# A change to a kernel

A Trainium2 kernel in Tile. Each change is traced through the code before it is run; then its result is given, and at the end why.

## The inputs

From the reference program:

~~~python
D_MODEL = 1024
BATCH = 1
SEQ = 1024
DEPTH = 1
DEC_BATCH = 8
DEC_SEQ = 1
PAST_LEN = 8192
PAGE_SIZE = 128
RMS_EPS = 1e-6
SC_DIM = D_MODEL
SC_WIDTH = 3
SSM_D_INNER = 2 * D_MODEL
SSM_HEAD_DIM = 64
SSM_HEADS = SSM_D_INNER // SSM_HEAD_DIM
SSM_STATE = 128
SSM_GROUPS = 4
SSM_CONV = 4
SSM_CHUNK = 128
SSM_CONV_DIM = SSM_D_INNER + 2 * SSM_GROUPS * SSM_STATE
MEM_LEN = 256
ATTN_HEADS = 4
ATTN_HEAD_DIM = D_MODEL // ATTN_HEADS
ATTN_DIM = ATTN_HEADS * ATTN_HEAD_DIM
N_BRANCHES = 3
FFN_HIDDEN = ((8 * D_MODEL // 3 + 255) // 256) * 256
IN_SIZES = (SC_DIM, SC_DIM, SC_DIM, SSM_D_INNER, SSM_CONV_DIM, SSM_HEADS, ATTN_DIM, N_BRANCHES * D_MODEL)
IN_COLS = sum(IN_SIZES)
kernel_name = 'hybrid_gated_conv_ssd_memattn_step'
~~~

The reference program's inputs, by name, type and shape:

~~~text
x_prompt: float32 [1, 1024, 1024]
x_sample: float32 [8, 1, 1024]
mem_prompt: float32 [1, 256, 1024]
cache_mem_k: float32 [1, 8, 256, 4, 256]
cache_mem_v: float32 [1, 8, 256, 4, 256]
state_conv: float32 [1, 8, 2, 1024]
state_ssm_conv: float32 [1, 8, 3, 3072]
state_ssm: float32 [1, 8, 32, 64, 128]
norm_mix_w: float32 [1, 1024]
w_in: float32 [1, 1024, 12320]
sc_conv_w: float32 [1, 3, 1024]
w_sc_out: float32 [1, 1024, 1024]
ssm_conv_w: float32 [1, 4, 3072]
ssm_conv_b: float32 [1, 3072]
ssm_dt_bias: float32 [1, 32]
ssm_a_log: float32 [1, 32]
ssm_d: float32 [1, 32]
ssm_norm_w: float32 [1, 2048]
w_ssm_out: float32 [1, 2048, 1024]
norm_mem_w: float32 [1, 1024]
w_mem_k: float32 [1, 1024, 1024]
w_mem_v: float32 [1, 1024, 1024]
w_attn_o: float32 [1, 1024, 1024]
w_merge_o: float32 [1, 1024, 1024]
norm_ffn_w: float32 [1, 1024]
w_ffn_gate: float32 [1, 1024, 2816]
w_ffn_up: float32 [1, 1024, 2816]
w_ffn_down: float32 [1, 2816, 1024]
norm_final_w: float32 [1024]
~~~

## The kernel

This version passes the check below. Parts that the changes do not touch are left out, as marked.

~~~python
from collections import deque
from contextlib import ExitStack, nullcontext
import concourse.bass as bass
import concourse.tile as tile
from concourse import mybir
from concourse.masks import make_identity
from concourse._compat import with_exitstack
F32 = mybir.dt.float32
F32R = mybir.dt.float32r
AF = mybir.ActivationFunctionType
ALU = mybir.AluOpType
AX = mybir.AxisListType
PSUM = bass.MemoryType.PSUM
DRAM = bass.MemoryType.DRAM
P = 128
D = 1024
T = 1024
NS = 8
TT = T + NS
NCH = 3
CW = TT // NCH
HT = TT // 2
HC = HT // 2
# ... lines 24 to 30 left out
NCK = T // P
MEM = 256
AH = 4
FH = 2816
NF = FH // P
C_SCB, C_SCC, C_SCX, C_Z, C_XBC, C_DT, C_Q, C_G = 0, 1024, 2048, 3072, 5120, 8192, 8224, 9248
@with_exitstack
def tile_kernel(ctx: ExitStack, tc, a, o):
    nc = tc.nc
    V, S, G, PE, SY = nc.vector, nc.scalar, nc.gpsimd, nc.tensor, nc.sync
    def f32(t):
        return t.bitcast(F32)
# ... lines 43 to 48 stand in the diff
    dp = ctx.enter_context(tc.tile_pool(name="scratch", bufs=1, space=DRAM))
    psm = ctx.enter_context(tc.tile_pool(name="psm", bufs=2, space=PSUM))
    mm_stack = ExitStack()
    pmm = [None]
    def mm_ps(name):
        return pmm[0].tile([P, NCH, 512], F32, tag="mm", name=name)
    def sm_ps(name):
        return psm.tile([P, 512], F32, tag="sm", name=name)
    def dram(name, shape):
        return dp.tile(shape, F32, tag=name, name=name)
    def act_tile(part, name, dt=F32R, shape=(P, TT)):
        return ap_.tile(list(shape), dt, tag=part, name=name)
    THIRDS = ((252, 0, 260), (512, 260, 772), (1024, 772, TT))
    def flat(ps):
        return ps.rearrange("p n c -> p (n c)")[:, 252 : 252 + TT]
    def thirds(ps, x):
        f = ps.rearrange("p n c -> p (n c)")
        for at, lo, hi in THIRDS:
            yield f[:, at : at + hi - lo], x[:, lo:hi]
    ident = cp.tile([P, P], F32, tag="ident", name="ident")
# ... lines 69 to 75 stand in the diff
    )
    root = cp.tile([P, 1], F32, tag="root", name="root")
    S.activation(root, ones[:, 0:1], AF.Sqrt)
    prm = cp.tile([P, 208], F32, tag="prm", name="prm")
    PC = {}
    def rsqrt(pool, out, src, n, shape, name):
        v = pool.tile(shape, F32, tag="rs_v" + name, name="rs_v")
        t = pool.tile(shape, F32, tag="rs_t" + name, name="rs_t")
        V.tensor_scalar(v, src, 1.0 / n, EPS, op0=ALU.mult, op1=ALU.add)
        ins = S.activation(t, v, AF.Sqrt)
        V.reciprocal(out, t)
        V.tensor_mul(t, out, out)
        V.scalar_tensor_tensor(t, v, -0.5, t, op0=ALU.mult, op1=ALU.mult)
        V.scalar_tensor_tensor(out, t, 1.5, out, op0=ALU.add, op1=ALU.mult)
        return ins.ins
    def minus_two_roots(v, r, t):
        S.activation(t, v, AF.Ln)
        S.activation(r, t, AF.Exp, scale=-0.5)
        S.activation(t, r, AF.Square)
        V.tensor_mul(t, v, t)
        V.scalar_tensor_tensor(t, t, -3.0, r, op0=ALU.add, op1=ALU.mult)
    prev = {}
    def in_turn(key, ins):
        if key in prev:
            tc.add_manual_dep(
                ins.ins, prev[key].name,
                mybir.DependencyInfo(mybir.DependencyClass.NoSync, mybir.DependencyReason.DATA),
                reason="in_turn",
            )
        prev[key] = ins.ins
    loaded = {}
    def load_raw(src, name):
        raw = wp.tile([P, 1024], F32, tag="raw", name=name + "r")
        if len(src.shape) == 3:
            in_turn("raw", SY.dma_start(raw.rearrange("p (k c) -> p k c", k=src.shape[1]), src))
        else:
            in_turn("raw", SY.dma_start(raw, src))
# ... lines 113 to 124 left out
    def weights(src, name):
        raw = loaded.pop(name, None)
        if raw is None:
            raw = load_raw(src, name)
        hi = wp.tile([P, 1024], F32R, tag="whi", name=name + "h")
        lo = wp.tile([P, 1024], F32R, tag="wlo", name=name + "l")
        in_turn("hi", S.copy(hi, raw))
        in_turn("lo", V.tensor_sub(lo, raw, f32(hi)))
        return hi, lo
    def ev_tile(name, shape=(P, TT + 4), dt=F32):
        return ev.tile(list(shape), dt, tag="ev", name=name)
    def split_act(src, name):
        hi = act_tile("ah", name + "h")
        lo = act_tile("al", name + "l")
        S.copy(hi, src)
        V.tensor_sub(lo, src, f32(hi))
        return hi, lo
    pend = deque()
    def tick():
        if pend:
            f = pend.popleft()
            if f is not None:
                f()
    def flush():
        while pend:
            tick()
    pace = [3, 0.0]
    seam, owed = [], []
    def gemm(w, acts, name, width=P, off=0):
        hi, lo = w
        ps = mm_ps(name)
# ... lines 156 to 160 left out
        for k, (ah, al) in enumerate(acts):
# ... lines 162 to 164 left out
                owed.pop()()
            for _ in range(marks.count(k)):
                tick()
            ks = slice(k * width + off, k * width + off + P)
            for i, (wt, x) in enumerate(((hi, ah), (hi, al), (lo, ah))):
                for po, xc in thirds(ps, x):
                    PE.matmul(po, wt[:, ks], xc, start=(k == 0 and i == 0), stop=(k == nk - 1 and i == 2))
        return ps
    def wblock(w, col):
        return w[:, col : col + P].rearrange("(k p) c -> p k c", p=P)
    HS = [slice(0, HT), slice(HT, TT)]
# ... lines 176 to 184 stand in the diff
        f = hv(ps)
        for lo, hi in HALF:
            yield f[:, lo:hi], x[:, at + lo : at + hi]
    def st_raw(src, name):
        raw = wp.tile([P, 1024], F32, tag="raw", name=name)
        in_turn("raw", SY.dma_start(raw.rearrange("p (k c) -> p k c", k=KD), src))
        return raw
    def st_split(src, name, n=1024):
        hi = wp.tile([P, 1024], F32R, tag="whi", name=name + "h")
        lo = wp.tile([P, 1024], F32R, tag="wlo", name=name + "l")
        in_turn("hi", S.copy(hi[:, :n], src))
        in_turn("lo", V.tensor_sub(lo[:, :n], src, f32(hi)[:, :n]))
        return hi, lo
    def st_ps(tag, name):
        return pst[0].tile([P, 2, 512], F32, tag=tag, name=name)
    def st_prod(forms, ps, w, off, f, start):
        for kt in range(4):
            xh, xl = forms[f][kt]
            ks = slice(off + kt * P, off + (kt + 1) * P)
            for i, (wt, x) in enumerate(((w[0], xh), (w[0], xl), (w[1], xh))):
                for po, xc in halves_of(ps, x):
                    PE.matmul(
                        po, wt[:, ks], xc, start=(start and kt == 0 and i == 0), stop=(kt == 3 and i == 2),
                        skip_group_check=True,
                    )
    def st_early(blocks, forms):
        for first in range(0, len(blocks), 3):
            held = []
            for i, (src1, nm, out, keep) in enumerate(blocks[first : first + 3]):
                wA = st_split(st_raw(src1, f"{nm}Er"), f"{nm}E")
                ps = st_ps(f"m{i}", f"{nm}e")
                o1 = out()
                st_prod(forms, ps, wA, 0, "B11", True)
                S.copy(o1[:, HS[1]], hv(ps))
                held.append((wA, ps, o1, keep))
            for wA, ps, o1, keep in held:
# ... lines 221 to 236 stand in the diff
        return sb
    def st_sums2(*args):
        return st_split(st_adds2(*args), f"{args[3]}T")
    def st_begin(src1, src2, nm, sums):
        raw1, raw2 = st_raw(src1, f"{nm}r1"), st_raw(src2, f"{nm}r2")
        wA = st_split(raw1, f"{nm}A")
        sa = sums(f"{nm}sa")
        V.tensor_add(sa[:, :512], raw2[:, :512], raw2[:, 512:])
        V.tensor_add(sa[:, 512:], sa[:, :512], raw1[:, :512])
        wS = st_split(sa, f"{nm}S")
        return raw1, raw2, sa, wA, wS
    def strassen(src1, src2, forms, nm, sums, outs, early=None, after_t3=None, ready=None, hook=None, add=False, begun=None, mid=None):
        if begun is not None:
# ... lines 250 to 256 stand in the diff
            st_prod(forms, ps, w, off, f, start)
        def put(o, ps):
            if add:
                V.tensor_tensor(o, hv(ps), o, op=ALU.add)
            else:
                S.copy(o, hv(ps))
        o11, o12, o21, o22 = outs()
        if early is None:
            pc = st_ps(tags[2], f"{nm}{tags[2]}")
            if begun is None:
                wA = st_split(raw1, f"{nm}A")
            prod(pa, wA, 0, "B11", True)
        else:
            tick()
        if ready is not None:
            raw1, raw2, sa, wS, wT = ready
        elif early is not None:
            raw1, raw2, sa, wS = st_sums(src1, src2, nm, sums, freed[0])
        else:
            if begun is None:
                sa = sums(f"{nm}sa")
                V.tensor_add(sa[:, :512], raw2[:, :512], raw2[:, 512:])
                V.tensor_add(sa[:, 512:], sa[:, :512], raw1[:, :512])
                wS = st_split(sa, f"{nm}S")
            put(o11, pa)
        if ready is None:
            sb = st_adds2(raw1, raw2, sa, nm, sums)
# ... lines 284 to 287 left out
        prod(pb, wS, 0, "T1", True)
        put(o22, pb)
        prod(pa, wS, 512, "nT2", early is not None)
        if early is None:
            put(o12, pa)
            prod(pc, wA, 512, "B21", True)
            V.tensor_tensor(o11, hv(pc), o11, op=ALU.add)
        else:
            S.copy(o21, o12)
            V.tensor_sub(o22, o22, o12)
            freed[0] = V.tensor_tensor(o12, hv(pa), o12, op=ALU.add).ins
        if mid is not None:
            mid()
        if ready is None:
            wT = st_split(sb, f"{nm}T")
        tick()
        prod(pa, wT, 0, "T3", False)
        if after_t3 is not None:
            after_t3()
        V.tensor_tensor(o22, o22, hv(pa), op=ALU.subtract)
        prod(pb, wT, 512, "B22", False)
        V.tensor_tensor(o12, o12, hv(pb), op=ALU.subtract)
        tick()
        wD = st_split(raw2[:, 512:], f"{nm}D", 512)
        prod(pa, wD, 0, "T4", False)
        if early is not None:
            V.tensor_tensor(o21, hv(pa), o21, op=ALU.add)
            return o21
        return hv(pa)
    def split_to(hi, lo, src, behind=None):
        S.copy(hi, src)
        with nullcontext() if behind is None else tc.issue_after(behind):
            V.tensor_sub(lo, src, f32(hi))
    xT_d = dram("xT_d", [KD, P, TT])
    sc_d = dram("sc_d", [8, P, TT])
    yb_d = dram("yb_d", [16, P, TT])
    at_d = dram("at_d", [8, P, TT])
    gt_d = dram("gt_d", [24, P, TT])
    mg_d = dram("mg_d", [KD, P, TT])
    yr_d = dram("yr_d", [KD, P, TT])
    yg_d = dram("yg_d", [KD, P, TT])
    xs_d = dram("xs_d", [24, P, TT])
    zs_d = dram("zs_d", [16, P, TT])
    r_d = dram("r_d", [1, TT])
    x2_d = dram("x2_d", [KD, P, TT])
# ... lines 333 to 338 stand in the diff
    ac_d = dram("ac_d", [GROUPS, NCK, HPG, P])
    ea_d = dram("ea_d", [GROUPS, NCK, HPG, P])
# ... lines 341 to 349 stand in the diff
    ch_stack = ExitStack()
    ch = ch_stack.enter_context(tc.tile_pool(name="ch", bufs=1))
    h_sc = ch.tile([P, 8, 16], F32, tag="h_sc", name="h_sc")
    h_xc = ch.tile([P, 24, 24], F32, tag="h_xc", name="h_xc")
    xn = [(act_tile("ah", f"xnh{k}"), act_tile("al", f"xnl{k}")) for k in range(KD)]
    xw = [act_tile(("ah", "al")[k % 2], f"xw{k}", F32) for k in range(KD)]
    with tc.tile_pool(name="p0", bufs=1) as p0, tc.tile_pool(name="pop", bufs=1, space=PSUM) as pop:
        ps_b0, ps_c0 = (
            [pop.tile([P, 512], F32, tag=f"{n}{i}", name=f"ps_{n}{i}") for i in range(3)] for n in ("B", "C")
        )
        xin = []
        def load_x(i):
            t = ev_tile(f"x{i}", (P, D)) if i < 5 else p0.tile([P, D], F32, tag=f"x{i}", name=f"x{i}")
            SY.dma_start(t, a["x_prompt"][0, i * P : (i + 1) * P, :])
            xin.append(t)
        for i in range(2):
            load_x(i)
        for col, name in ((16 * P, "wB0"), (20 * P, "wC0")):
            loaded[name] = load_raw(wblock(w_in, C_XBC + col), name)
        w_dt = load_raw(wblock(w_in, C_DT), "wdt")
        for i in range(2, NCK):
            load_x(i)
        xs_sb = p0.tile([NS, D], F32, tag="xs", name="xs_sb")
# ... lines 373 to 376 left out
        ps = sm_ps("ps_mix")
# ... lines 378 to 381 left out
        at = 0
        for key, src, n in (
            ("mem", a["norm_mem_w"], 8),
            ("ffn", a["norm_ffn_w"], 8),
# ... lines 386 to 389 left out
        ):
# ... lines 391 to 395 left out
            done = 0
# ... lines 397 to 418 left out
        def part(g):
# ... lines 420 to 424 left out
        def to_xn(g, k, ps):
            hi, lo = xn[k]
# ... lines 427 to 473 left out
        def first_weights(ins, cast):
# ... lines 475 to 477 left out
                hi = wp.tile([P, 1024], F32R, tag="whi", name=name + "h")
# ... lines 479 to 481 left out
            for raw, hi in ws:
                lo = wp.tile([P, 1024], F32R, tag="wlo", name="wl")
                with tc.issue_after(ins):
                    in_turn("lo", V.tensor_sub(lo, raw, f32(hi)))
                yield hi, lo
        def first_products(g, k):
            c, n = part(g), parts[g][1]
            ah, al = xn[k]
            ks = slice(k * P, (k + 1) * P)
            for ps, (wh, wl) in ((ps_b0, w_b0), (ps_c0, w_c0)):
                bank, at_c = places[g]
                po = ps[bank][:, at_c : at_c + n]
# ... lines 494 to 537 left out
        for u, ps in zip(firsts, (ps_b0, ps_c0)):
# ... lines 539 to 545 left out
        for u, ps in zip(firsts, (ps_b0, ps_c0)):
# ... lines 547 to 552 left out
        ps = sm_ps(f"ps_h{nr}_{q0}")
# ... lines 554 to 574 left out
        ps = sm_ps("ps_dtT")
# ... lines 576 to 589 left out
        V.tensor_scalar(mx, x0, 0.0, None, op0=ALU.max)
        V.scalar_tensor_tensor(u, x0, -1.0, x0, op0=ALU.mult, op1=ALU.min)
        S.activation(u, u, AF.Exp)
        V.tensor_scalar(z, u, 2.0, None, op0=ALU.add)
# ... lines 594 to 599 left out
        V.scalar_tensor_tensor(q, q, 1.0, z, op0=ALU.add, op1=ALU.mult)
        V.scalar_tensor_tensor(dt_flat, q, 2.0, mx, op0=ALU.mult, op1=ALU.add)
# ... lines 602 to 608 left out
        ps = sm_ps("ps_ac")
# ... lines 610 to 624 left out
        for half in range(2):
# ... lines 626 to 635 left out
    def dt_sample():
# ... lines 637 to 642 left out
        ps = sm_ps("ps_ex")
        for i in range(4):
            exs = pd_.tile([NS, 1024], F32, tag="wide", bufs=2, name=f"exs{i}")
            val = dtT[:NS, 8, :] if i < 2 else esm
            hv = val[:, (i % 2) * 16 : (i % 2) * 16 + 16]
# ... lines 648 to 658 left out
    def conv(acc, u, hist, key, ct, nt, taps, bias):
        w = [par(key, j * nt + ct) for j in range(taps)]
        hv = hist[:, ct, :].rearrange("p (b j) -> p b j", j=taps - 1)
# ... lines 662 to 673 left out
    def sc_pairs(ct):
        accs = []
        for i in (ct, ct + 1):
# ... lines 677 to 681 left out
            pa = strassen(
# ... lines 683 to 694 left out
        pend.extend([steps.popleft() for _ in range(2)])
# ... lines 696 to 698 left out
        pa = strassen(
# ... lines 700 to 726 left out
    def xbc_pair(c1, c2, after_t3=None):
# ... lines 728 to 731 left out
        pa = strassen(
# ... lines 733 to 739 left out
        ps = proj(C_Z + i * P, f"z{i}")
# ... lines 741 to 743 left out
    def plain_pair(col, dst, i, nm, func, hook=None, after_t3=None):
# ... lines 745 to 748 left out
        pa = strassen(
# ... lines 750 to 764 left out
    def sp_tile(shape, tag, name, bufs=2, at="ssd"):
        return pool[at].tile(shape, F32, tag=tag, bufs=bufs, name=name)
    def bc_rows():
        ps = sm_ps("psbc")
# ... lines 769 to 782 left out
        samp[p] = act_tile(("ah", "al")[p % 2], f"st{p}", F32), samp["r"]
# ... lines 784 to 820 left out
        pend.extend([steps.popleft() for _ in range(n)])
        pair()
        assert not pend
    def ssd_pieces(g, xg, bcg, hold):
# ... lines 825 to 827 left out
        live = {}
# ... lines 829 to 874 left out
        def second(c):
# ... lines 876 to 881 left out
            if c > 0:
                po = sm_ps("po" + nm)
# ... lines 884 to 889 left out
            py = sm_ps("py" + nm)
# ... lines 891 to 900 left out
        def third(c):
# ... lines 902 to 908 left out
            else:
                s_new = state["next"]
                ins = V.tensor_tensor(s_new, pss, s_new, op=ALU.add)
# ... lines 912 to 962 left out
        zs = act_tile(("ah", "al")[t % 2], f"zs{g}{t}", F32)
# ... lines 964 to 984 left out
    def group_norm(g, xg, hold):
# ... lines 986 to 1004 left out
        def scale(ts):
# ... lines 1006 to 1013 left out
        for half in range(2):
# ... lines 1015 to 1021 left out
    pfx = pa_stack.enter_context(tc.tile_pool(name="xfx", bufs=3, side="right"))
# ... lines 1023 to 1032 left out
    def fx_tile(part, name, shape):
        return pfx.tile(list(shape), F32R, tag=part, name=name)
# ... lines 1035 to 1039 left out
        for kt in (k0, k0 + 1):
            split_to(*xforms[f][kt], raw(kt))
    def make_forms():
        for k0 in (0, 2):
            for kt in (k0, k0 + 1):
                b11, b12, _, _ = halves(kt)
                V.tensor_sub(b11, b12, b11)
            split_form("T1", k0, fx_tile, lambda kt: halves(kt)[0])
        for k0 in (0, 2):
            for kt in (k0, k0 + 1):
                b11, b12, _, b22 = halves(kt)
                V.tensor_sub(raw3[kt // 2][:, HS[kt % 2]], b22, b12)
                V.tensor_sub(b22, b11, b22)
            split_form("nT2", k0, fx_tile if k0 == 0 else act_tile, lambda kt: halves(kt)[3])
    def make_forms4():
        for k0 in (0, 2):
            for kt in (k0, k0 + 1):
                _, _, b21, b22 = halves(kt)
                V.scalar_tensor_tensor(b21, b22, -1.0, b21, op0=ALU.mult, op1=ALU.subtract)
            split_form("T4", k0, act_tile, lambda kt: halves(kt)[2])
    def again(rb):
        ts = []
        for kt in range(4):
            if kt % 2 == 0:
                ts.append(ev_tile(f"again{kt}"))
            b12 = ts[-1][:, HS[kt % 2]]
# ... lines 1066 to 1087 left out
        ps = sm_ps(f"ps_mt{m}{half}")
# ... lines 1089 to 1092 left out
    def mem_split(m, half, ps):
        hi, lo = memT[m]
# ... lines 1095 to 1104 left out
        for half in range(2):
            mem_split(m, half, pss[half])
    pss_kv = []
    def kv_block(j, q):
# ... lines 1109 to 1115 left out
        for k2 in range(2):
            k = q * 2 + k2
            ks = slice(k2 * 512, (k2 + 1) * 512)
# ... lines 1119 to 1140 left out
        for kt in range(4):
# ... lines 1142 to 1146 left out
    st_stack = ExitStack()
    pst[0] = st_stack.enter_context(tc.tile_pool(name="pst1", bufs=1, space=PSUM))
# ... lines 1149 to 1188 left out
    def load_group(g):
        xg, bcg, _ = groups[g]
        for i, part in ((16, "ah"), (20, "al")):
# ... lines 1192 to 1195 left out
            t = act_tile(("ah", "al")[i % 2], f"x{g}{i}", F32)
# ... lines 1197 to 1202 left out
        for kt in range(4):
# ... lines 1204 to 1210 left out
        pool[name] = ssd.enter_context(tc.tile_pool(name=name, bufs=2, side="right"))
# ... lines 1212 to 1236 left out
        nm = f"{i}{m}"
# ... lines 1238 to 1247 left out
        ps = gemm(weights(wblock(w, m * P), f"wo{nm}"), acts, f"po{nm}")
# ... lines 1249 to 1262 left out
    for i, (src, w) in enumerate(ins[:3]):
# ... lines 1264 to 1281 left out
        pend.append(lambda g=g, hold=hold: [z_load(g, t, hold) for t in range(2)])
# ... lines 1283 to 1300 left out
        ps = sm_ps(f"pcs{w}_{q}")
# ... lines 1302 to 1308 left out
        states.append(lambda q=q: conv_state(tail_xc, q, 11, o["p_xconv"][0, 0], o["s_xconv"][0, :, 2, :], 3))
    att_stack = ExitStack()
    at = att_stack.enter_context(tc.tile_pool(name="att", bufs=2))
    if True:
# ... lines 1313 to 1408 left out
        slot = [None]
# ... lines 1410 to 1417 left out
        def a_scores(h, l2):
# ... lines 1419 to 1421 left out
            for i in range(2):
                ls = slice((l2 * 2 + i) * P, (l2 * 2 + i + 1) * P)
                po = ps[:, i * MEM : (i + 1) * MEM]
# ... lines 1425 to 1435 left out
                heads[h][1] = [(act_tile("ah", f"pTh{h}{m}"), act_tile("al", f"pTl{h}{m}")) for m in range(2)]
# ... lines 1437 to 1449 left out
        def a_out(h, dk):
            ot = ev_tile(f"ot{h}{dk}")
            ds = slice(h * 256 + dk * P, h * 256 + (dk + 1) * P)
            for n in range(2):
# ... lines 1454 to 1460 left out
                S.copy(ot[:, c], ps)
            S.dma_start(at_d[2 * h + dk, :, :T], ot[:, :T])
# ... lines 1463 to 1466 left out
        for h in range(AH):
            for l2 in range(LAG + 4):
                late = [(a_probs, h, l2 - LAG)] if l2 >= LAG else []
                pieces.append(late + ([(a_scores, h, l2)] if l2 < 4 else []))
            if h + 1 < AH:
                pieces.append([(a_load, h + 1)])
            pieces.append([(a_out, h, 0)])
            pieces.append([(a_out, h, 1)])
            if h == 1:
                pieces.extend([[], [], [], []])
        at_ = 2
        for b in range(NS):
            for fs in (
                [(s_query, b), (s_keys, b, 0)], [(s_keys, b, 1)], [(s_scores, b, 0)], [(s_scores, b, 1)]
            ):
                pieces[at_].extend(fs)
# ... lines 1483 to 1485 left out
        for b in range(NS):
            late += [[(s_out, b)], [(states[b],)] if b < 4 else []]
        late += [[], [(s_back,)]]
        pieces.extend([] for _ in range(at_ + len(late) - len(pieces)))
        for i, fs in enumerate(late):
            pieces[at_ + i].extend(fs)
        def run(fs):
            for f, *args in fs:
                f(*args)
        pend.extend(lambda fs=fs: run(fs) for fs in pieces)
        pace[:] = len(pend) / (len(outs) - 1.4) + 1e-6, 0.0
        while pend:
# ... lines 1498 to 1503 stand in the diff
        while len(outs) > 1:
            run_next(outs)
    def big(name):
        return ph2.tile([P, TT], F32, tag="big", bufs=8, name=name)
    merged = []
    out_in(at_d)
    for m in range(KD):
        w = weights(wblock(a["w_attn_o"][0], m * P), f"wo3{m}")
        if m + 1 < KD:
            loaded[f"wo3{m + 1}"] = load_raw(wblock(a["w_attn_o"][0], (m + 1) * P), f"wo3{m + 1}")
        merged.append(big(f"mg{m}"))
# ... lines 1515 to 1519 left out
        ps = gemm(w, acts, f"po3{m}")
# ... lines 1521 to 1523 left out
    aux_stack = ExitStack()
    auxp = aux_stack.enter_context(tc.tile_pool(name="aux", bufs=3))
# ... lines 1526 to 1530 left out
    def norm_half(half, sq):
        rfs[half] = out = ev_tile(f"rf{half}")
        t, r = sq[:, :HT], sq[:, HT:TT]
        pss = [sm_ps(f"psf{half}{n}")[:, :HC] for n in range(2)]
        cs = [slice(n * HC, (n + 1) * HC) for n in range(2)]
        for ps, c in zip(pss, cs):
            PE.matmul(ps, ones, sq[:, c], start=True, stop=True)
        for ps, c in zip(pss, cs):
            S.activation(t[:, c], ps, AF.Ln, bias=root)
        S.activation(r, t, AF.Exp, scale=-0.5)
        S.activation(t, r, AF.Square)
        for ps, c in zip(pss, cs):
            V.scalar_tensor_tensor(t[:, c], ps, EPS, t[:, c], op0=ALU.add, op1=ALU.mult)
        V.scalar_tensor_tensor(out[:, :HT], t, -3.0, r, op0=ALU.add, op1=ALU.mult)
    def normed(m, half):
        t = x2[m][:, HS[half]]
        V.scalar_tensor_tensor(t, t, par("ffn", m), rfs[half][:, :HT], op0=ALU.mult, op1=ALU.mult)
        return t
    forms = {}
    fx = {}
    def form(f, kt, src, behind=None):
        if kt % 2 == 0:
            mk = fx.get(f) or (lambda part, nm: act_tile(part, nm, shape=(P, 2, HT)))
            pair = (mk("ah", f"{f}{kt}h"), mk("al", f"{f}{kt}l"))
            forms.setdefault(f, []).extend(tuple(t[:, i, :] for t in pair) for i in range(2))
        split_to(*forms[f][kt], src, behind)
# ... lines 1557 to 1563 stand in the diff
            xt = aux(f"xT{half}{m}")
            SY.dma_start(xt[:, :HT], xT_d[m][:, HS[half]])
            wh, wl = weights(wblock(a["w_merge_o"][0], m * P), f"wm{half}{m}")
            if half == 0:
                x2[m] = big(f"x2_{m}")
            t = x2[m][:, HS[half]]
            def merge_part(out, ns):
                for k, (ah, al) in enumerate(mg):
                    if k in (0, 3, 6) and ns[0] == 0:
                        tick()
                    ks = slice(k * P, (k + 1) * P)
                    for i, (wt, x) in enumerate(((wh, ah), (wh, al), (wl, ah))):
                        for n, po in zip(ns, out):
                            lo, hi = HALF[n]
                            PE.matmul(
                                po, wt[:, ks], x[:, half * HT + lo : half * HT + hi],
                                start=(k == 0 and i == 0), stop=(k == KD - 1 and i == 2),
                            )
            if half == 1 and m == KD - 1:
                for n, (lo, hi) in enumerate(HALF):
                    ps = sm_ps(f"pm{half}{m}{n}")[:, : hi - lo]
                    merge_part([ps], (n,))
                    V.tensor_tensor(t[:, lo:hi], ps, xt[:, lo:hi], op=ALU.add)
            else:
                ps = mm_ps(f"pm{half}{m}")
                merge_part([hv(ps)[:, lo:hi] for lo, hi in HALF], (0, 1))
                V.tensor_tensor(t, hv(ps), xt[:, :HT], op=ALU.add)
            if m == 0:
                S.activation(sq[:, :HT], t, AF.Square)
            else:
                S.activation(xt[:, :HT], t, AF.Square)
                V.tensor_add(sq[:, :HT], sq[:, :HT], xt[:, :HT])
            S.dma_start(x2_d[m][:, HS[half]], t)
        if half == 0:
            pend.extend([None, None] + [lambda sq=sq: norm_half(0, sq)] + [None])
            for kt in range(4):
                pend.extend([lambda kt=kt: form_first(kt), None, lambda kt=kt: form_second(kt), None])
        else:
            flush()
            norm_half(1, sq)
    aux_stack.close()
    mm_stack.close()
    st_stack = ExitStack()
# ... lines 1607 to 1613 stand in the diff
    for i, (nm, j) in enumerate(((n, j) for j in range(4) for n in "gu")):
        def keep(t, i=i, key=(nm, j)):
            if i == 0:
                early[key] = t
            else:
                early[key] = e_d[i - 1]
                S.dma_start(e_d[i - 1], t)
        blocks.append(
            (wblock(ffn[nm], j * P), f"{nm}{j}", lambda nm=nm, j=j: ev_tile(f"{nm}{j}e")[:, :TT], keep)
        )
    st_early(blocks, forms)
    for kt in range(4):
        b12, b11 = normed(kt, 1), x2[kt][:, HS[0]]
        V.tensor_sub(b11, b12, b11)
        form("T1", kt, b11)
    ev_sums = lambda n: ev_tile(n, (P, 1024))
    g0 = st_sums(wblock(ffn["g"], 0), wblock(ffn["g"], 9 * P), "g0", ev_sums)
    for kt in range(4):
        t1, b22 = x2[kt][:, HS[0]], normed(kt + 4, 1)
        V.tensor_sub(t1, t1, b22)
        form("nT2", kt, t1)
    for kt in range(4):
        b12, b22 = x2[kt][:, HS[1]], x2[kt + 4][:, HS[1]]
        V.tensor_sub(b12, b22, b12)
        form("T3", kt, b12)
    g0 = (*g0, st_sums2(*g0[:3], "g0", ev_sums))
    for kt in range(4):
        form("B22", kt, x2[kt + 4][:, HS[1]])
    def last_forms():
# ... lines 1643 to 1648 stand in the diff
        e = early.get((nm, j))
        def outs():
            if (nm, j) == ("g", 0):
                o.append(e)
            else:
                o.append(big(f"{nm}{j}o1"))
                if e is not None:
                    SY.dma_start(o[0], e)
            o.append(big(f"{nm}{j}o2"))
            return tuple(t[:, c] for t in o for c in HS)
        src = ffn[nm]
        pa = strassen(
            wblock(src, j * P), wblock(src, j2 * P), forms, f"{nm}{j}",
            ev_sums, outs, e, ready=g0 if (nm, j) == ("g", 0) else None,
            mid=last_forms if (nm, j) == ("g", 0) else None,
        )
        return o[0], o[1], pa
    PARTS = (1, 11)
# ... lines 1667 to 1673 stand in the diff
        S.activation(s2[:, HS[0]], pa, AF.Silu, scale=-1.0)
        u1, u2, pa = hidden_pair("u", j, j2)
        V.tensor_mul(s1, s1, u1)
        V.tensor_mul(s2[:, HS[1]], s2[:, HS[1]], u2[:, HS[1]])
        V.scalar_tensor_tensor(s2[:, HS[0]], pa, -1.0, s2[:, HS[0]], op0=ALU.mult, op1=ALU.mult)
        if j2 != j + 4:
            SY.dma_start(h_d[j], s1)
            SY.dma_start(h_d[j2], s2)
            continue
        (b11, b12), (b21, b22) = ([t[:, c] for c in HS] for t in (s1, s2))
        (t1, t3_), (t2, t4) = ([t[:, c] for c in HS] for t in (u1, u2))
        V.tensor_sub(t1, b12, b11)
        V.tensor_sub(t2, t1, b22)
# ... lines 1687 to 1693 stand in the diff
        return split_act(t[:, :TT], f"h{j}")
    def w_down(js, m2, tiles):
        nk = len(js)
        n = nk * 256
        src = a["w_ffn_down"][0, js[0] * P : (js[-1] + 1) * P, m2 * 256 : (m2 + 1) * 256]
        t = wp.tile([P, 1024], F32, tag="raw", name=f"wd{js[0]}{m2}r")
        SY.dma_start(t[:, :n].rearrange("p (k c) -> p k c", k=nk), src.rearrange("(k p) c -> p k c", p=P))
        hi, lo = tiles
        S.copy(hi[:, :n], t[:, :n])
        V.tensor_sub(lo[:, :n], t[:, :n], f32(hi)[:, :n])
        return hi, lo
    def hidden_forms(part, fs, names):
        for name in names:
            f = NAMES.index(name)
            for i in (0, 2):
                t = ev_tile(f"{name}{part}{i}")
                SY.dma_start(
                    t[:, :TT].rearrange("p (k c) -> p k c", k=2),
                    hf_d[f, 4 * part + i : 4 * part + i + 2].rearrange("k p c -> p k c"),
                )
                mk = fx["T4"] if name == "T4" else lambda tag, nm: act_tile(tag, nm, shape=(P, 2, HT))
                hi, lo = (mk(tag, f"{name}{part}{i}{tag}") for tag in ("ah", "al"))
                split_to(hi, lo, t[:, :TT].rearrange("p (k c) -> p k c", k=2))
                fs.setdefault(name, []).extend((hi[:, n, :], lo[:, n, :]) for n in range(2))
    def down_src(part, m):
        return tuple(
            a["w_ffn_down"][0, PARTS[part] * P : (PARTS[part] + 8) * P, (m + i) * P : (m + i + 1) * P].rearrange(
                "(k p) c -> p k c", p=P
            )
            for i in range(2)
        )
    def down_pairs(part, fs, begun):
        for m in range(0, KD, 2):
            pa = strassen(
                *down_src(part, m), fs, f"d{part}{m}", ev_sums,
                lambda m=m: tuple(x2[m + i][:, c] for i in range(2) for c in HS), add=True,
                begun=begun if m == 0 else None,
            )
            o21 = x2[m + 1][:, HS[0]]
            V.tensor_tensor(o21, o21, pa, op=ALU.subtract)
    def residual(m):
        t = ev_tile(f"x2r{m}")
        SY.dma_start(t[:, :TT], x2_d[m])
        V.tensor_add(x2[m], x2[m], t[:, :TT])
    for part, js in enumerate(([0], [9, 10])):
        hl = [hidden(j) for j in js]
        cols = 1024 // len(js)
        rows = a["w_ffn_down"][0, js[0] * P : (js[-1] + 1) * P].rearrange("(k p) c -> p k c", p=P)
        ws = [weights(rows[:, :, c : c + cols], f"wd{js[0]}{c}") for c in range(0, D, cols)]
        fs = {}
        hidden_forms(part, fs, NAMES[:3])
        begun = st_begin(*down_src(part, 0), f"d{part}0", ev_sums)
        tags = ("m0", "m1", "m2") if count[0] % 2 == 0 else ("m2", "m1", "m0")
        puts = []
        for m in range(KD):
            if not part:
                x2[m] = big(f"x3_{m}")
            for half in range(2):
                ps = st_ps(tags[(2 * m + half) % 3], f"pd{part}{m}{half}")
                for k, (ah, al) in enumerate(hl):
                    ks = slice(k * cols + m * P % cols, k * cols + m * P % cols + P)
                    wh, wl = ws[m * P // cols]
                    for i, (wt, x) in enumerate(((wh, ah), (wh, al), (wl, ah))):
                        for po, xc in halves_of(ps, x, half * HT):
                            PE.matmul(po, wt[:, ks], xc, start=(k == 0 and i == 0), stop=(k == len(hl) - 1 and i == 2))
                t = x2[m][:, HS[half]]
                if part:
                    V.tensor_tensor(t, hv(ps), t, op=ALU.add)
                elif m == 0:
# ... lines 1763 to 1768 stand in the diff
        with nullcontext() if part else tc.issue_after(puts[7]):
            hidden_forms(part, fs, NAMES[4:])
        if not part:
            pend.extend([None] * 3 + [lambda m=m: residual(m) for m in range(KD)] + [None])
        down_pairs(part, fs, begun)
        assert not pend
    pst_stack.close()
    st_stack.close()
    pmm[0] = ctx.enter_context(tc.tile_pool(name="pmm3", bufs=2, space=PSUM))
    fin = ctx.enter_context(tc.tile_pool(name="fin", bufs=1))
# ... lines 1779 to 1782 left out
    def w_last(m2):
        wd.append(w_down(js, m2, (act_tile("ah", f"wl{m2}h"), act_tile("al", f"wl{m2}l"))))
    for m2 in range(4):
        w_last(m2)
# ... lines 1787 to 1792 left out
    def out_rows(tiles, yts):
        i0, nt = tiles[0], len(tiles)
        s2 = st[:, 2 * i0 : 2 * (i0 + nt)].rearrange("p (t h) -> p t h", h=2)
        V.tensor_tensor(ss[:, i0 : i0 + nt], s2[:, :, 0], s2[:, :, 1], op=ALU.add)
        rsqrt(fin, rst[:, i0 : i0 + nt], ss[:, i0 : i0 + nt], D, [P, nt], f"f{i0}")
        for i, n, yt in yts:
            if i < 4:
                V.tensor_scalar(yt[:n, :], yt[:n, :], rst[:n, i : i + 1], None, op0=ALU.mult)
            else:
                S.activation(yt[:n, :], yt[:n, :], AF.Copy, scale=rst[:n, i : i + 1])
            SY.dma_start(o["y_p"][0, i * P : (i + 1) * P, :] if i < NCK else o["y_s"][:, 0, :], yt[:n, :])
    def finish(tiles):
        yts = []
        for i in tiles:
            n = P if i < NCK else NS
# ... lines 1808 to 1818 left out
    def row_products(i, parts, hl):
        cs = slice(i * P, (i + 1) * P)
        for ps, b0, nb in parts:
            for j in range(nb):
                po = ps[:, j * 256 : (j + 1) * 256]
                wh, wl = wd[b0 + j]
                for k, (ah, al) in enumerate(hl):
                    ks = slice(k * 256, (k + 1) * 256)
# ... lines 1827 to 1848 left out
        held = []
# ... lines 1850 to 1864 left out
        V.scalar_tensor_tensor(r, s_, 1.5, r, op0=ALU.add, op1=ALU.mult)
# ... lines 1866 to 1872 left out
    for n3, (c0, c1, tiles) in enumerate(
        ((5 * P, TT, (5, 6, 7, 8)), (0, 384, (0, 1, 2)))
    ):
        w = c1 - c0
        for ms in ((0, 1), (2, 3, 4), (5, 6, 7)) if n3 == 0 else ((0, 1, 2), (3, 4, 5), (6, 7)):
# ... lines 1878 to 1882 left out
            for k, (ah, al) in enumerate(hl):
                for m, pb in zip(ms, pbs):
                    wh, wl = wd[m // 2]
                    ks = slice(k * 256 + (m % 2) * P, k * 256 + (m % 2) * P + P)
# ... lines 1887 to 1905 left out
def kernel(**inputs):
# ... lines 1907 to 1913 left out
    for name in _INS:
        x = _np.ascontiguousarray(inputs[name])
        arrays[f"in_{name}_dram"] = x
        ins[name] = nc.dram_tensor(f"in_{name}_dram", x.shape, _mybir.dt.from_np(x.dtype), kind="ExternalInput").ap()
    for name, shape in _OUTS:
        outs[name] = nc.dram_tensor(f"out_{name}_dram", shape, F32, kind="ExternalOutput").ap()
# ... lines 1920 to 1923 left out
~~~

## The check

Each version is built for the chip and then run in the instruction-level simulator with its race detector on. The run must end, and the outputs must be finite and agree with the reference within bounds. A version can fail by a data race, a semaphore race, a deadlock, NaN or inf, wrong values, a read of memory that it has not written, or a refusal by the build. The simulator fills memory that was never written with NaN and refuses most reads of bytes that still belong to an earlier tile. Tile gives a tile its slot at its first write; tiles of one tag take their slots in the order in which the code first writes them, while other ready work may be reordered; a deadlock over slots is found when the kernel is built.

## Change 1, to the kernel above

~~~diff
--- before.py
+++ after.py
@@ -43,6 +43,8 @@
     def bc(ap, shape):
         return ap.to_broadcast(shape)
     cp = ctx.enter_context(tc.tile_pool(name="const", bufs=1))
+    cx_stack = ExitStack()
+    cx = cx_stack.enter_context(tc.tile_pool(name="const2", bufs=1, side="right"))
     wp = ctx.enter_context(tc.tile_pool(name="weights", bufs=3))
     ap_ = ctx.enter_context(tc.tile_pool(name="acts", bufs=12))
     ev = ctx.enter_context(tc.tile_pool(name="ev", bufs=5))
@@ -69,7 +71,7 @@
     make_identity(nc, ident)
     ones = cp.tile([P, P], F32, tag="ones", name="ones")
     V.memset(ones, 1.0)
-    tri = cp.tile([P, P], F32, tag="tri", name="tri")
+    tri = cx.tile([P, P], F32, tag="tri", name="tri")
     G.affine_select(
         out=tri, in_=ones, pattern=[[1, P]], compare_op=ALU.is_ge, fill=0.0,
         base=0, channel_multiplier=-1,
@@ -176,9 +178,11 @@
     pst = [None]
     freed = [None]
     count = [0]
+    last_tags = [None]
     def b3(t, n):
         return t.rearrange("p (a b) -> p a b", a=n)
     HALF = ((0, 256), (256, HT))
+    LW = 260
     def hv(ps):
         return ps.rearrange("p n c -> p (n c)")[:, 256 : 256 + HT]
     def halves_of(ps, x, at=0):
@@ -221,16 +225,19 @@
                 st_prod(forms, ps, wA, 512, "B21", False)
                 S.copy(o1[:, HS[0]], hv(ps))
                 keep(o1)
+    adder = [V]
+    def plus(out, x, y):
+        return adder[0].tensor_tensor(out, x, y, op=ALU.add)
     def st_sums(src1, src2, nm, sums, behind=None):
         raw1, raw2 = st_raw(src1, f"{nm}r1"), st_raw(src2, f"{nm}r2")
         sa = sums(f"{nm}sa")
         with nullcontext() if behind is None else tc.issue_after(behind):
-            V.tensor_add(sa[:, :512], raw2[:, :512], raw2[:, 512:])
-        V.tensor_add(sa[:, 512:], sa[:, :512], raw1[:, :512])
+            plus(sa[:, :512], raw2[:, :512], raw2[:, 512:])
+        plus(sa[:, 512:], sa[:, :512], raw1[:, :512])
         return raw1, raw2, sa, st_split(sa, f"{nm}S")
     def st_adds2(raw1, raw2, sa, nm, sums):
         sb = sums(f"{nm}sb")
-        V.tensor_add(sb[:, :512], raw1[:, :512], raw2[:, :512])
+        plus(sb[:, :512], raw1[:, :512], raw2[:, :512])
         V.scalar_tensor_tensor(
             sb[:, 512:], sa[:, 512:], -1.0, raw1[:, 512:], op0=ALU.mult, op1=ALU.subtract
         )
@@ -250,7 +257,7 @@
             raw1, raw2, sa, wA, wS = begun
         elif ready is None and early is None:
             raw1, raw2 = st_raw(src1, f"{nm}r1"), st_raw(src2, f"{nm}r2")
-        tags = ("m0", "m1", "m2") if count[0] % 2 == 0 else ("m2", "m1", "m0")
+        tags = last_tags[0] = ("m0", "m1", "m2") if count[0] % 2 == 0 else ("m2", "m1", "m0")
         count[0] += 1
         pa, pb = (st_ps(t, f"{nm}{t}") for t in tags[:2])
         def prod(ps, w, off, f, start):
@@ -333,6 +340,8 @@
     h_d = dram("h_d", [NF, P, TT])
     hf_d = dram("hf_d", [7, 8, P, HT])
     e_d = dram("e_d", [7, P, TT])
+    lr_d = dram("lr_d", [2, 4, P, HT])
+    lf_d = dram("lf_d", [2, 5, P, 4, HC])
     q_d = dram("q_d", [8, P, TT])
     k_d = dram("k_d", [2, P, D])
     v_d = dram("v_d", [2, P, D])
@@ -341,9 +350,9 @@
     bc_d = dram("bc_d", [GROUPS, NS, 2, P])
     qs_d = dram("qs_d", [NS, D])
     os_d = dram("os_d", [NS, D])
-    tail_sc = cp.tile([P, 1, 10, 8], F32, tag="tail_sc", name="tail_sc")
-    tail_xc = cp.tile([P, 3, 11, 8], F32, tag="tail_xc", name="tail_xc")
-    qs = cp.tile([P, 8, NS], F32, tag="qs", name="qs")
+    tail_sc = cx.tile([P, 1, 10, 8], F32, tag="tail_sc", name="tail_sc")
+    tail_xc = cx.tile([P, 3, 11, 8], F32, tag="tail_xc", name="tail_xc")
+    qs = cx.tile([P, 8, NS], F32, tag="qs", name="qs")
     w_in = a["w_in"][0]
     ph1 = ExitStack()
     cn = ph1.enter_context(tc.tile_pool(name="cn", bufs=1))
@@ -1498,6 +1507,7 @@
             run_next(outs)
         pace[:] = 3, 0.0
         att_stack.close()
+        cx_stack.close()
         ph2 = ctx.enter_context(tc.tile_pool(name="ph2", bufs=1))
         assert not pend
         outs.append(Step(wblock(a["w_attn_o"][0], 0), "wo30", None))
@@ -1557,7 +1567,9 @@
     def form_first(kt):
         form("B11", kt, normed(kt, 0))
     def form_second(kt):
-        form("B21", kt, normed(kt + 4, 0))
+        b21 = normed(kt + 4, 0)
+        SY.dma_start(lr_d[0, kt], b21)
+        form("B21", kt, b21)
     for half in range(2):
         sq = ev_tile(f"sq{half}")
         for m in range(KD):
@@ -1607,7 +1619,10 @@
     pst_stack = ExitStack()
     pst[0] = pst_stack.enter_context(tc.tile_pool(name="pst", bufs=1, space=PSUM))
     pfx = st_stack.enter_context(tc.tile_pool(name="fx", bufs=2))
-    fx["T4"] = lambda part, nm: pfx.tile([P, 2, HT], F32R, tag=part, name=nm)
+    pstg = st_stack.enter_context(tc.tile_pool(name="stage", bufs=1))
+    def ring_tile(name):
+        return pfx.tile([P, 4 * LW], F32R, tag="ring", bufs=4, name=name)
+    fx["T4"] = lambda part, nm: ring_tile(nm)[:, :TT].rearrange("p (k c) -> p k c", k=2)
     ffn = {"g": a["w_ffn_gate"][0], "u": a["w_ffn_up"][0]}
     early = {}
     blocks = []
@@ -1643,6 +1658,7 @@
         for kt in range(4):
             t2, b21 = x2[kt][:, HS[0]], x2[kt + 4][:, HS[0]]
             V.scalar_tensor_tensor(t2, t2, -1.0, b21, op0=ALU.mult, op1=ALU.subtract)
+            SY.dma_start(lr_d[1, kt], t2)
             form("T4", kt, t2, freed[0])
     def hidden_pair(nm, j, j2):
         o = []
@@ -1667,7 +1683,182 @@
     NAMES = ("B11", "T1", "nT2", "B21", "T3", "B22", "T4")
     pairs = [(0, 9)] + [(p + i, p + i + 4) for p in PARTS for i in range(4)] + [(10, 19), (20, 21)]
     hs = {}
-    for n, (j, j2) in enumerate(pairs):
+    leaf_tiles = {}
+    def leaf_forms(l):
+        xy = []
+        def fetch():
+            for i in range(2):
+                t = ev_tile(f"lr{l}{i}")
+                xy.append(t[:, :TT].rearrange("p (k h c) -> p k h c", k=2, h=2))
+                SY.dma_start(b3(t[:, :TT], 2), lr_d[l, 2 * i : 2 * i + 2].rearrange("k p c -> p k c"))
+        def b(i, j):
+            return xy[i - 1][:, :, j - 1, :]
+        def put(i, src):
+            if i < 5:
+                t = pstg.tile([P, 4, HC], F32R, tag="stage", name=f"lf{l}{i}")
+            else:
+                t = leaf_tiles[l, i] = act_tile(("ah", "al")[i % 2], f"lf{l}{i}", shape=(P, 4, HC))
+            S.copy(t[:, 0:2, :], src)
+            V.tensor_sub(t[:, 2:4, :], src, f32(t)[:, 0:2, :])
+            if i < 5:
+                SY.dma_start(lf_d[l, i], f32(t))
+        def t1():
+            V.tensor_sub(b(1, 1), b(1, 2), b(1, 1))
+            put(1, b(1, 1))
+        def t2():
+            V.tensor_sub(b(1, 1), b(1, 1), b(2, 2))
+            put(2, b(1, 1))
+        def t3():
+            V.tensor_sub(b(1, 2), b(2, 2), b(1, 2))
+            put(4, b(1, 2))
+        def t4():
+            V.scalar_tensor_tensor(b(1, 1), b(1, 1), -1.0, b(2, 1), op0=ALU.mult, op1=ALU.subtract)
+            put(6, b(1, 1))
+        return [
+            fetch, lambda: put(0, b(1, 1)), t1, t2, lambda: put(3, b(2, 1)), t3, lambda: put(5, b(2, 2)), t4,
+        ]
+    w_count = [0]
+    def w_half(src, name):
+        n = src.shape[-1]
+        t = wp.tile([P, 1024], F32R, tag=("whi", "wlo")[w_count[0] % 2], name=name)
+        w_count[0] += 1
+        in_turn("hi", S.copy(t[:, :n], src))
+        in_turn("lo", V.tensor_sub(t[:, 512 : 512 + n], src, f32(t)[:, :n]))
+        return t[:, :512], t[:, 512:]
+    ring = deque()
+    wanted = deque((l, i) for _ in range(4, len(pairs)) for l in range(2) for i in range(5))
+    def ring_load():
+        if wanted:
+            l, i = wanted.popleft()
+            t = ring_tile(f"rg{l}{i}").rearrange("p (a c) -> p a c", a=4)[:, :, :HC]
+            SY.dma_start(f32(t), lf_d[l, i])
+            ring.append(t)
+    def leaf_prod(po, w, at, l, i, start):
+        t = ring.popleft() if i < 5 else leaf_tiles[l, i]
+        for k in range(2):
+            ks = slice(at + k * P, at + (k + 1) * P)
+            for n, (wt, x) in enumerate(((w[0], t[:, k, :]), (w[0], t[:, 2 + k, :]), (w[1], t[:, k, :]))):
+                PE.matmul(
+                    po, wt[:, ks], x, start=(start and k == 0 and n == 0), stop=(k == 1 and n == 2),
+                    skip_group_check=True,
+                )
+        if i < 5:
+            ring_load()
+    def leaf_begin(l, n):
+        j = pairs[n][l]
+        nm = f"l{l}{n}"
+        t1, t2 = (ev_tile(f"{nm}{i}", (P, 1024)) for i in "ab")
+        c = slice(j * P, (j + 1) * P)
+        for i in range(2):
+            r = slice((4 + 2 * i) * P, (6 + 2 * i) * P)
+            SY.dma_start(
+                b3(t1[:, 768 * i : 768 * i + 256], 2), ffn["g"][r, c].rearrange("(k p) c -> p k c", p=P)
+            )
+        SY.dma_start(b3(t2[:, 512:], 4), ffn["u"][4 * P : 8 * P, c].rearrange("(k p) c -> p k c", p=P))
+        plus(t1[:, 256:512], t2[:, 512:768], t2[:, 768:])
+        plus(t1[:, 512:768], t1[:, 256:512], t1[:, :256])
+        plus(t2[:, :256], t1[:, :256], t2[:, 512:768])
+        plus(t2[:, 256:512], t1[:, 512:768], t1[:, 768:])
+        return t1, t2
+    def leaf(l, n, tiles, og, ou, after):
+        nm = f"l{l}{n}"
+        t1, t2 = tiles
+        (g1, g2), (u1, u2) = ((t[:, :HC], t[:, HC:]) for t in (og, ou))
+        pa = sm_ps(f"{nm}pa")[:, :HC]
+        def add(o, ps):
+            V.tensor_tensor(o, ps, o, op=ALU.add)
+        def sub(o, ps):
+            V.tensor_tensor(o, o, ps, op=ALU.subtract)
+        def fresh(i):
+            return sm_ps(f"{nm}pb{i}")[:, :HC]
+        w = w_half(t1[:, :512], f"{nm}w1")
+        leaf_prod(pa, w, 0, l, 0, True)
+        add(g1, pa)
+        pb = fresh(1)
+        leaf_prod(pb, w, 256, l, 1, True)
+        add(u2, pb)
+        sub(g2, pb)
+        yield
+        w = w_half(t1[:, 512:], f"{nm}w2")
+        leaf_prod(pa, w, 0, l, 2, False)
+        add(g2, pa)
+        pb = fresh(3)
+        leaf_prod(pb, w, 256, l, 3, True)
+        add(g1, pb)
+        yield
+        w = w_half(t2[:, :512], f"{nm}w3")
+        leaf_prod(pa, w, 0, l, 4, False)
+        sub(u2, pa)
+        pb = fresh(5)
+        leaf_prod(pb, w, 256, l, 5, True)
+        add(g2, pb)
+        yield
+        w = w_half(t2[:, 768:], f"{nm}w4")
+        leaf_prod(pa, w, 0, l, 6, False)
+        sub(u1, pa)
+        after()
+    def chain(i, src1, src2, nm, o):
+        at = 2 * (i + 1) % 3
+        pa, pb = (st_ps(last_tags[0][(at + n) % 3], f"{nm}c{n}") for n in range(2))
+        raw1, raw2 = st_raw(src1, f"{nm}r1"), st_raw(src2, f"{nm}r2")
+        w = w_half(raw1[:, :512], f"{nm}A")
+        sa = ev_sums(f"{nm}sa")
+        plus(sa[:, :512], raw2[:, :512], raw2[:, 512:])
+        plus(sa[:, 512:], sa[:, :512], raw1[:, :512])
+        plus(raw1[:, :512], raw1[:, :512], raw2[:, :512])
+        plus(raw1[:, 512:], raw1[:, 512:], sa[:, 512:])
+        o11, o12, o21, o22 = (t[:, c] for t in o for c in HS)
+        st_prod(forms, pa, w, 0, "B11", True)
+        S.copy(o11, hv(pa))
+        yield
+        w = w_half(sa[:, :512], f"{nm}S")
+        st_prod(forms, pb, w, 0, "T1", True)
+        S.copy(o22, hv(pb))
+        yield
+        w = w_half(sa[:, 512:], f"{nm}S2")
+        st_prod(forms, pa, w, 0, "nT2", False)
+        V.tensor_tensor(o12, hv(pa), o22, op=ALU.subtract)
+        yield
+        w = w_half(raw1[:, :512], f"{nm}T")
+        st_prod(forms, pa, w, 0, "T3", False)
+        V.tensor_tensor(o22, o22, hv(pa), op=ALU.subtract)
+        S.copy(o21, hv(pa))
+        yield
+        w = w_half(raw1[:, 512:], f"{nm}U")
+        st_prod(forms, pb, w, 0, "B22", True)
+        V.tensor_tensor(o12, hv(pb), o12, op=ALU.add)
+    def store_pair(n, f, t):
+        SY.dma_start(hf_d[f, n - 1], t)
+    def first_done(n, s1, s2, u1, u2):
+        j, j2 = pairs[n]
+        S.activation(s1, s1, AF.Silu)
+        V.tensor_mul(s1, s1, u1)
+        if j2 != j + 4:
+            SY.dma_start(h_d[j], s1)
+            return
+        (b11, b12), b22 = (s1[:, c] for c in HS), s2[:, HS[1]]
+        t1, t3_ = (u1[:, c] for c in HS)
+        V.tensor_sub(t1, b12, b11)
+        V.tensor_sub(t3_, b22, b12)
+        for f, t in ((0, b11), (1, t1), (4, t3_), (5, b22)):
+            store_pair(n, f, t)
+    def second_done(n, s1, s2, u1, u2):
+        j, j2 = pairs[n]
+        S.activation(s2[:, HS[0]], s2[:, HS[0]], AF.Silu, scale=-1.0)
+        V.scalar_tensor_tensor(s2[:, HS[0]], u2[:, HS[0]], -1.0, s2[:, HS[0]], op0=ALU.mult, op1=ALU.mult)
+        if j2 != j + 4:
+            SY.dma_start(h_d[j2], s2)
+            return
+        t1, b21, b22 = u1[:, HS[0]], s2[:, HS[0]], s2[:, HS[1]]
+        t2, t4 = (u2[:, c] for c in HS)
+        V.tensor_sub(t2, t1, b22)
+        V.scalar_tensor_tensor(t4, t2, -1.0, b21, op0=ALU.mult, op1=ALU.subtract)
+        for f, t in ((2, t2), (3, b21), (6, t4)):
+            store_pair(n, f, t)
+    for n, (j, j2) in enumerate(pairs[:4]):
+        if n == 1:
+            adder[0] = G
+            pend.extend(leaf_forms(0) + leaf_forms(1))
         s1, s2, pa = hidden_pair("g", j, j2)
         S.activation(s1, s1, AF.Silu)
         S.activation(s2[:, HS[1]], s2[:, HS[1]], AF.Silu)
@@ -1687,7 +1878,40 @@
         V.tensor_sub(t3_, b22, b12)
         V.scalar_tensor_tensor(t4, t2, -1.0, b21, op0=ALU.mult, op1=ALU.subtract)
         for f, t in enumerate((b11, t1, t2, b21, t3_, b22, t4)):
-            SY.dma_start(hf_d[f, n - 1], t)
+            store_pair(n, f, t)
+    flush()
+    for _ in range(4):
+        ring_load()
+    jobs = deque()
+    ready = deque()
+    def leaf_next():
+        l, n, og, ou, after = jobs.popleft()
+        return leaf(l, n, ready.popleft(), og, ou, after)
+    for n in range(4, len(pairs)):
+        j, j2 = pairs[n]
+        tiles = []
+        for i, nm in enumerate("gu"):
+            oo = [big(f"{nm}{j}o{h}") for h in (1, 2)]
+            tiles += oo
+            side = leaf_next() if n > 4 else iter(())
+            for step, _ in enumerate(
+                chain(2 * (n - 4) + i, *(wblock(ffn[nm], x * P) for x in (j, j2)), f"{nm}{j}", oo)
+            ):
+                next(side, None)
+                if step == 2 and (n > 4 or i):
+                    ready.append(leaf_begin(0, n) if i else leaf_begin(1, n - 1))
+            for _ in side:
+                pass
+            s2, u2 = tiles[1], oo[1]
+            if i == 0:
+                S.activation(s2[:, HS[1]], s2[:, HS[1]], AF.Silu)
+            else:
+                V.tensor_mul(s2[:, HS[1]], s2[:, HS[1]], u2[:, HS[1]])
+        s1, s2, u1, u2 = tiles
+        done = (n, s1, s2, u1, u2)
+        jobs.append((0, n, s1[:, HS[0]], u1[:, HS[0]], lambda done=done: first_done(*done)))
+        jobs.append((1, n, s2[:, HS[0]], u2[:, HS[0]], lambda done=done: second_done(*done)))
+    count[0] = 0 if last_tags[0][0] == "m0" else 1
     def hidden(j):
         t = ev_tile(f"hr{j}")
         SY.dma_start(t[:, :TT], h_d[j])
@@ -1763,6 +1987,13 @@
                     V.tensor_copy(t, hv(ps))
                 else:
                     puts.append(S.copy(t, hv(ps)).ins)
+            if not part:
+                if m % 4 == 0:
+                    side = leaf_next()
+                if m == 1:
+                    ready.append(leaf_begin(1, len(pairs) - 1))
+                    adder[0] = V
+                next(side, None)
         count[0] += 1
         with nullcontext() if part else tc.issue_after(puts[3]):
             hidden_forms(part, fs, NAMES[3:4])
~~~

### Trace

1. Hunks in order.
   - Pool `cx`, side right, takes `tri`, `tail_sc`, `tail_xc`, `qs` and closes after `att_stack`.
   - `last_tags` and `LW = 260` are added.
   - `plus` goes through `adder[0]` (V, later G, later V again).
   - DRAM scratch `lr_d`, `lf_d` is added.
   - `form_second` and `last_forms` store B21 and T4 into `lr_d`.
   - A `ring` tag with 4 buffers and a `stage` pool replace the old T4 tiles.
   - New code: `leaf_forms`, `w_half` (tags `whi`/`wlo`), `leaf_prod`, `leaf_begin`, `leaf`, `chain`, `first_done`, `second_done`.
   - Pairs 0..3 keep `hidden_pair`; pairs from 4 on run `chain`, from pair 5 on with the previous pair's leaves beside it.
   - The last pair's two leaves run inside the part-0 loop over `m` of the down projection.

2. Is the algebra of `leaf` right? Call the weight quarters A11 and A12 (gate) and A21 and A22 (up).
   - `t1` becomes [A11, S1, S1+A11, A12], with S1 = A21+A22.
   - `t2` becomes [A11+A21, S1+A11+A12, A21, A22].
   - `leaf_forms` gives B11, T1 = b12−b11, T1−b22, B21, b22−b12, B22 and T4, in the order that `leaf_prod` takes them.
   - `g1` gets A11·B11 + A12·B21. `u2` gets S1·T1 − U3, `g2` gets U2 − S1·T1 + S4·B22, and `u1` loses the last `pa`. These are the four blocks.

3. Is `chain` right? `o12 = pa − o22`, then `+ S4·B22`. `o22 −= pa` follows T3, and `o21` copies `pa` with its sign turned, which `Silu` with `scale=-1.0` and the `-1.0` multiply undo. `raw1` is overwritten after `w_half(raw1[:, :512])` reads it, an ordering that Tile keeps. The values hold.

4. Job pairing. At n=4, i=1, step 2: `leaf_begin(0, 4)`. At n=5, i=0 the job (0,4) pops it, and step 2 appends (1,4). At i=1 the job (1,4) pops that, and step 2 appends (0,5). After the last n, `jobs` holds (0,last) and (1,last), and `ready` holds (0,last). In the down loop, m=0 pops it, m=1 appends (1,last), and m=4 pops that. The counts match.

5. `ring`: 4 loads first, then one after each of five products per leaf. `wanted` has 10 entries per pair in (l,i) order, and `leaf` consumes i = 0..4 in that order. Each load follows the product that pops the oldest tile, so a slot comes free.

6. PSUM: `psm` has 2 banks and `pst` has three tiles of 2 banks, 8 in all. In a leaf `pa` stays and `pb` uses the second `sm` slot; each `pb` is read by V before the next. This closes.

7. `plus` on G: all operands are F32 in SBUF (`ev`, `raw`), so the rule that GpSimd has no PSUM access is kept. `adder[0] = V` is set at m=1, after the `leaf_begin` there.

8. `big` has `bufs=8`. Pair n writes g o1, g o2, u o1, u o2. They stay live until the leaves (0,n) and (1,n) end during pair n+1. So pairs n and n+1 fill 8 slots, and pair n+2 finds pair n's four free. Within the chain loop this works.

9. `big` in the down loop. On entry the last pair (20, 21) holds `s1, s2, u1, u2`, four slots, because its leaves have not run. `x2[m] = big(f"x3_{m}")` then takes the other four for m=0..3. `x3_4` needs a fifth, so it waits for a tile of the last pair. `s1` and `u1` go free only after leaf (0,last) runs `first_done`, coded at m=3. Code order is satisfiable if that leaf can run to its end by then.

10. Can leaf (0,last) run? Its first piece calls `w_half(t1[:, :512], ...)`, which allocates a `whi` or `wlo` tile from `wp`, made with `bufs=3`. Holders of these tags in code order before it, in part 0:
    - `ws`: `cols = 1024 // 1`, so one `weights(...)` call, one `whi` and one `wlo`. It is read by every product of m=0..7.
    - `begun = st_begin(...)`: `wA = st_split(raw1, ...)`, one each. Its readers are in `down_pairs`, after the loop.
    - the same `begun`: `wS = st_split(sa, ...)`, one each, also read only in `down_pairs`.

    That is 3 of 3 in both tags. Whichever tag `w_count[0] % 2` picks, the tile is fourth.

11. Which of the three can go free first? `wA` and `wS` need products into `st_ps` tiles of tags m0..m2, coded after the 16 of the loop. `ws` goes free when the products of index 0..15 (2m+half) are done. Those use the `pst` tags in rotation, one slot each:
    - indices 0..7 (m=0..3) drain into `x3_0..x3_3`;
    - index 8 (m=4, half 0) is multiplied into its tile, but its copy to `x3_4` has no `big` slot;
    - index 9 (m=4, half 1) goes into the second tag, its copy also waiting;
    - index 10 (m=5, half 0) goes into the third, and its copy to `x3_5` waits behind `x3_4`;
    - index 11 needs the tag of index 8, whose tile has not been read out.

    So products 11..15 cannot start, and `ws` is not released.

12. Does reordering of ready work break this? The circle is: `w_half` of leaf (0,last) waits for a `whi`/`wlo` slot; `ws` waits for products 11..15; product 11 waits for the copy of index 8; that copy waits for a `big` slot; the slot waits for `first_done`, which follows the leaf's last piece. Every link is a slot or data dependency, so no order of ready work opens it. Could `w_half` be first-written before `begun`? Tiles of one tag are first written in code order, and `st_begin` stands above the loop.

13. Does part 1 contradict the count? There `js=[9, 10]` gives two `weights` pairs plus two of `begun`, four against three slots. But `ws[0]` is last read at m=3 (`m * P // 512`), and x2 already exists, so its release does not hang on `wS`. In the code before the change, part 0 had exactly three pairs and nothing more in the loop, and the last pair's `big` tiles had no work waiting in the loop. The new calls add the missing link.

14. Other places. Whether right-side pools nest properly around `cx_stack.close()`, and whether `pstg` with the four ring tiles fits, hangs on lines left out; no verdict rests on it. `lr_d` and `lf_d` are written before they are fetched, with DRAM tiles tracked by Tile.

15. Ranking: the arithmetic and the pairing of jobs look sound. The one certain fault is the circular wait over `whi`/`wlo`, `pst` and `big` slots in part 0 of the down loop, present on every schedule. It would be found when the kernel is built, before any value is computed. The forecast is a deadlock.

Verdict before the run: it deadlocks (chance of passing: 6 in 100).

### Result

The version deadlocked.

~~~text
DeadlockException: Deadlock detected!
Tile rg04_24181 (needed by I-24182, InstDMACopy from kernel.py::1734) is waiting for a slot of tag 'ring' of pool 'fx' (bufs=4); all of that tag's slots are held by rg00_23909, rg01_23950, rg02_23960, rg03_24000.
Tile d02r2_24688 (needed by I-24689, InstDMACopy from kernel.py::194) is waiting for a slot of tag 'raw' of pool 'weights' (bufs=3); all of that tag's slots are held by d00r1_24139, d00r2_24141, d02r1_24686.
Tile B2100_24449 (needed by I-24450, InstDMACopy from kernel.py::1934) is waiting for a slot of tag 'ev' of pool 'ev' (bufs=5); all of that tag's slots are held by d00sa_24147, l010a_24011, l010b_24012, l110a_24212, l110b_24213.
Tile l010w1_24172 (needed by I-24173, InstTensorCopy from kernel.py::1725) is waiting for a slot of tag 'whi' of pool 'weights' (bufs=3); all of that tag's slots are held by d00Ah_24143, d00Sh_24150, wd00h_24099.
Tile x3_4_24310 (needed by I-24318, InstTensorCopy from kernel.py::1989) is waiting for a slot of tag 'big' of pool 'ph2' (bufs=8); all of that tag's slots are held by g20o1_23605, g20o2_23606, u20o1_23848, u20o2_23849, x3_0_24154, x3_1_24195, x3_2_24243, x3_3_24280.
Tile pd051_24358 (needed by I-24359, InstMatmult from kernel.py::1982) is waiting for a slot of tag 'm0' of pool 'pst' (bufs=1); all of that tag's slots are held by pd040_24311.
Tile pd060_24385 (needed by I-24386, InstMatmult from kernel.py::1982) is waiting for a slot of tag 'm2' of pool 'pst' (bufs=1); all of that tag's slots are held by pd041_24319.
Tile pd061_24393 (needed by I-24394, InstMatmult from kernel.py::1982) is waiting for a slot of tag 'm1' of pool 'pst' (bufs=1); all of that tag's slots are held by pd050_24350.
If the tiles on a line above must be live at the same time, raise bufs= for their tag or give some of them another tag.
  line 2151, in kernel: with _tile.TileContext(nc) as tc:
~~~

## Trying a fix

Steps 9 to 12 found it: l010w1 waits for whi, held by wd00h, d00Ah and d00Sh; x3_4 waits for big, pd051 for m0. Part 0 must free whi/wlo slots for the leaves, so its st_begin belongs after them; part 1 has no leaves.

~~~diff
--- before.py
+++ after.py
@@ -1967,5 +1967,6 @@
         fs = {}
         hidden_forms(part, fs, NAMES[:3])
-        begun = st_begin(*down_src(part, 0), f"d{part}0", ev_sums)
+        if part:
+            begun = st_begin(*down_src(part, 0), f"d{part}0", ev_sums)
         tags = ("m0", "m1", "m2") if count[0] % 2 == 0 else ("m2", "m1", "m0")
         puts = []
@@ -1996,4 +1997,6 @@
                 next(side, None)
         count[0] += 1
+        if not part:
+            begun = st_begin(*down_src(part, 0), f"d{part}0", ev_sums)
         with nullcontext() if part else tc.issue_after(puts[3]):
             hidden_forms(part, fs, NAMES[3:4])
~~~

During the leaves only ws holds whi and wlo, leaving two slots of each. Leaf (0,10) can then release s1 and u1 for x3_4 and x3_5; leaf (1,10) releases s2 and u2 for the last two. Moving d00sa behind l110b also eases ev. No slots are added. The remaining risk is values, races or a capacity limit that the deadlock hid, chiefly in the new ring and leaf code. Chance of passing: 77 in 100.

The patched version passed the check.

The pass confirms the cause: with part 0's `st_begin` coded after the loop, both last leaves run to their ends, and the values agree; the patched version was not run on a chip. The patch cures the fault and keeps the leaves in the loop. It gives up the head start of part 0's `st_begin`, which in the code now follows all 16 products. The two hunks are one move and were tested together.

## Why change 1 failed

The rule is the message's: a tile waits while all its tag's slots are held; the code gives `bufs`. Full tags alone are no fault: they deadlock only where no holder's last use can run, here because every holder of `whi` waits, directly or through other tags, on the tile that is refused. Before the change the last pair ended in the two `h_d` stores of its own pass, so its `big` tiles could come free without a weight tile from the down loop.

On a chip. The build stops while the instructions are being ordered, so no program exists and nothing reaches a chip.

On a chip. The build stops while the instructions are being ordered, so no program exists and nothing reaches a chip.

The trace in hindsight. The forecast of a deadlock was right. Steps 10 and 11 decided it: the three holders of `whi`, and products 11 to 15 kept back by the `pst` tags; step 12 closes the circle. Step 14 rested on left-out lines about space and pool nesting; the patched version keeps those pools and passes, so they stop nothing there. The order of first writes claimed in step 12 fits the message's list of holders. Steps 4 and 8, on job pairing and `big` in the chain loop, are unharmed by the result. One clause of step 1 is wrong and bears on nothing: only the `ring` tag replaces the old T4 tiles, while the `stage` pool serves the new `leaf_forms`.

To carry over. When work from a previous stage is moved into a loop that allocates tiles, list for every tag it needs the holders written earlier in the code and their last readers, and check that it can finish without waiting for anything that itself needs the slots that it frees.
